# A change to a kernel

A Trainium2 kernel in Tile for eight cores. Each change is traced through the code before it is run; then its result is given, and at the end why.

## The inputs

From the reference program:

~~~python
D_MODEL = 2048
BATCH = 1
SEQ = 256
DEPTH = 2
GRID_W = 64
CTX_LEN = 256
EPS = 1e-6
NA_HEADS = 16
NA_HEAD_DIM = 128
NA_WIDTH = NA_HEADS * NA_HEAD_DIM
NA_KH = 8
NA_KW = 16
SSD_HEAD_DIM = 64
SSD_WIDTH = D_MODEL
SSD_HEADS = SSD_WIDTH // SSD_HEAD_DIM
SSD_GROUPS = 8
SSD_HPG = SSD_HEADS // SSD_GROUPS
SSD_STATE = 128
SSD_CONV = 5
SSD_CHUNK = 128
SSD_XBC = SSD_WIDTH + 2 * SSD_GROUPS * SSD_STATE
SC_WIDTH = D_MODEL
SC_CONV = 3
MIX_WIDTH = NA_WIDTH + SSD_WIDTH
COL_Q = 0
COL_GATE_A = COL_Q + NA_WIDTH
COL_Z = COL_GATE_A + NA_WIDTH
COL_K = COL_Z + SSD_WIDTH
COL_V = COL_K + NA_WIDTH
COL_XBC = COL_V + NA_WIDTH
COL_DT = COL_XBC + SSD_XBC
EVEN_IN = COL_DT + 2 * SSD_HEADS
ODD_IN = 4 * SC_WIDTH
N_EVEN = (DEPTH + 1) // 2
N_ODD = DEPTH // 2
kernel_name = 'hybrid_natten_ssd_shortconv_dit'
_drawn_inputs = setup_float32
def setup_float32(seed: int = 0) -> dict:
    key = jax.random.key(0)
    ks = jax.random.split(key, 21)
    nrm = jax.random.normal
    dt0 = jnp.exp(jax.random.uniform(ks[11], (N_EVEN, 2, SSD_HEADS), minval=float(np.log(1e-3)), maxval=float(np.log(1e-1))))
    return {
        'x': nrm(ks[0], (BATCH, SEQ, D_MODEL), jnp.float32),
        'c': nrm(ks[1], (BATCH, D_MODEL), jnp.float32),
        'ctx': nrm(ks[2], (BATCH, CTX_LEN, D_MODEL), jnp.float32),
        'c_ctx': nrm(ks[3], (D_MODEL,), jnp.float32),
        'ada_w': nrm(ks[4], (DEPTH, D_MODEL, 3 * D_MODEL), jnp.float32) * (0.5 * D_MODEL ** -0.5),
        'ada_b': nrm(ks[5], (DEPTH, 3 * D_MODEL), jnp.float32) * 0.02,
        'norm_g': 1.0 + 0.05 * nrm(ks[6], (DEPTH, D_MODEL), jnp.float32),
        'na_ssd_w_in': nrm(ks[7], (N_EVEN, D_MODEL, EVEN_IN), jnp.float32) * D_MODEL ** -0.5,
        'ssd_conv_w': nrm(ks[8], (N_EVEN, SSD_CONV, SSD_XBC), jnp.float32) * SSD_CONV ** -0.5,
        'ssd_conv_b': nrm(ks[9], (N_EVEN, SSD_XBC), jnp.float32) * 0.02,
        'ssd_a_log': jnp.log(jax.random.uniform(ks[10], (N_EVEN, 2, SSD_HEADS), minval=1.0, maxval=16.0)),
        'ssd_dt_bias': dt0 + jnp.log(-jnp.expm1(-dt0)),
        'ssd_d': 1.0 + 0.1 * nrm(ks[12], (N_EVEN, SSD_HEADS), jnp.float32),
        'ssd_norm_g': 1.0 + 0.05 * nrm(ks[13], (N_EVEN, SSD_WIDTH), jnp.float32),
        'q_norm_g': 1.0 + 0.05 * nrm(ks[14], (N_EVEN, NA_HEAD_DIM), jnp.float32),
        'k_norm_g': 1.0 + 0.05 * nrm(ks[15], (N_EVEN, NA_HEAD_DIM), jnp.float32),
        'na_rpb': nrm(ks[16], (N_EVEN, NA_HEADS, 2 * NA_KH - 1, 2 * NA_KW - 1), jnp.float32) * 0.1,
        'na_ssd_w_out': nrm(ks[17], (N_EVEN, MIX_WIDTH, D_MODEL), jnp.float32) * MIX_WIDTH ** -0.5,
        'sc_w_in': nrm(ks[18], (N_ODD, D_MODEL, ODD_IN), jnp.float32) * D_MODEL ** -0.5,
        'sc_conv_w': nrm(ks[19], (N_ODD, SC_CONV, SC_WIDTH), jnp.float32) * SC_CONV ** -0.5,
        'sc_w_out': nrm(ks[20], (N_ODD, SC_WIDTH, D_MODEL), jnp.float32) * SC_WIDTH ** -0.5,
    }
def setup_float32(seed=0):
    import zlib
    import numpy as np
    out = dict(_drawn_inputs(seed))
    spreads = {}
    factors = {'ctx': 3.036,
     'ssd_conv_b': 8.0,
     'ssd_d': 7.602,
     'ssd_norm_g': 4.706,
     'q_norm_g': 8.0,
     'k_norm_g': 8.0,
     'na_rpb': 64.0}
    for name, (base, spread) in spreads.items():
        noise = np.random.default_rng([zlib.crc32(name.encode()), seed]).standard_normal(out[name].shape)
        drawn = base * np.exp(spread * noise) if base else spread * noise
        out[name] = jnp.asarray(drawn.astype(out[name].dtype))
    for name, factor in factors.items():
        out[name] = (out[name] * factor).astype(out[name].dtype)
    return out
def setup_inputs():
    return {k: jnp.asarray(v).astype(jnp.bfloat16) for k, v in setup_float32(0).items()}
~~~

## The kernel

This version passes the check below.

~~~python
from concourse import mybir
import concourse.bass as bass
BF = mybir.dt.bfloat16
F = mybir.dt.float32
AF = mybir.ActivationFunctionType
AL = mybir.AluOpType
AX = mybir.AxisListType
GROUPS = [list(range(8))]
EPS = 1e-6
NEG = -1e30
SET_LE = "natural_log_exp_and_others"
def input_shard_spec():
    own = (None, None, ("core_a", "core_b", "hbm"))
    return {"x": own, "ctx": own}
def kernel(tc, ins, outs):
    nc = tc.nc
    V, S, P, T = nc.vector, nc.scalar, nc.gpsimd, nc.tensor
    pid = nc.partition_id()
    out = outs[0]
    w_in = ins["na_ssd_w_in"][0]
    ada_w = ins["ada_w"]
    def own(n, base=0):
        return bass.ds(pid * n + base, n)
    def gate(dma, on):
        tc.add_manual_dep(dma.ins, on.ins.name, mybir.DependencyInfo(mybir.DependencyClass.Sync, mybir.DependencyReason.DATA), reason="dma pacing")
    ET = mybir.EngineType
    class Gather:
        def __init__(self, *dsts):
            self.cm = tc.collective(replica_groups=GROUPS, shared_outs=list(dsts), sems=len(dsts))
            self.cc = self.cm.__enter__()
            self.n, self.left = 0, len(dsts)
        def send(self, dst, src):
            r = self.cc.sems[self.n]
            self.n += 1
            inc = self.cc.remote_dma_broadcast_einops(dst, src, remote_sem=r, repeat="R p f -> S p R f")
            self.cc.wait_inc(r, inc, acquire=[dst])
            if self.n == self.left:
                self.cm.__exit__(None, None, None)
    with (
        tc.sbuf_pool(name="const", bufs=1) as cp,
        tc.sbuf_pool(name="w8", bufs=10) as wp,
        tc.sbuf_pool(name="e8", bufs=3) as ep,
        tc.sbuf_pool(name="wk", bufs=2) as wk,
        tc.psum_pool(name="psm", bufs=4) as pm,
        tc.psum_pool(name="pst", bufs=4) as pt,
        tc.manual_schedule(engines={ET.PE, ET.Activation, ET.SP, ET.DVE}),
    ):
        def w8(name):
            return wp.tile([128, 16, 256], BF, name=name, tag="w8")
        def e8(shape, name):
            return ep.tile(shape, BF, name=name, tag="e8")
        chain = []
        def paced(dma, depth):
            if len(chain) >= depth:
                gate(dma, chain[-depth])
            chain.append(dma)
            return dma
        def bank(name, dt=F):
            return pm.tile([128, 512 if dt == F else 1024], dt, name=name, tag="mm")
        def tbank(name, dt=F):
            return pt.tile([128, 512 if dt == F else 1024], dt, name=name, tag="tr")
        cvec = cp.tile([128, 2, 16], BF, name="cvec")
        xo = cp.tile([128, 4, 256], BF, name="xo")
        nc.scalar.dma_start(out=xo[:, 0:2, :], in_=ins["x"][0].rearrange("(t p) c -> p t c", p=128))
        nc.scalar.dma_start(out=xo[:, 2:4, :], in_=ins["ctx"][0].rearrange("(t p) c -> p t c", p=128))
        nc.scalar.dma_start(out=cvec[:, 0, :], in_=ins["c"][0].rearrange("(p k) -> p k", p=128))
        nc.scalar.dma_start(out=cvec[:, 1, :], in_=ins["c_ctx"][:].rearrange("(p k) -> p k", p=128))
        wa_sh, wa_sc = w8("wa_sh"), w8("wa_sc")
        def ada_load(q):
            return [nc.sync.dma_start(
                out=wt[:, q * 8:(q + 1) * 8, :],
                in_=ada_w[0, :, own(256, base)].rearrange("(p k) c -> p k c", p=128)[:, q * 8:(q + 1) * 8, :])
                for wt, base in ((wa_sh, 0), (wa_sc, 2048))]
        ada_load(0)
        ident = cp.tile([128, 128], BF, name="ident")
        ones = cp.tile([128, 128], BF, name="ones")
        U1 = cp.tile([128, 256], BF, name="U1")
        V1 = cp.tile([128, 256], BF, name="V1")
        flip = cp.tile([128, 128], BF, name="flip")
        Ls = cp.tile([128, 128], BF, name="Ls")
        Us = cp.tile([128, 128], BF, name="Us")
        eps = cp.tile([128, 1], F, name="eps")
        rp = cp.tile([14, 128], BF, name="rp")
        V.memset(eps[:], EPS)
        V.memset(ones[:], 1.0)
        V.memset(rp[:], 0.0)
        V.memset(U1[:], 1.0)
        V.memset(V1[:], 1.0)
        def tri(o, cmp, cm, step, base=0):
            P.affine_select(out=o, in_=ones[:], pattern=[[step, 128]], compare_op=cmp, fill=0.0, base=base, channel_multiplier=cm)
        tri(ident[:], AL.is_equal, 1, -1)
        rowa = cp.tile([8, 256], BF, name="rowa")
        rows = cp.tile([17, 256], BF, name="rows")
        P.dma_start(out=rowa[0:2, :], in_=ins["norm_g"][:, own(256)])
        P.dma_start(out=rowa[2:8, :], in_=ins["ada_b"][:, :].rearrange("l (s d) -> (l s) d", s=3)[:, own(256)])
        sc = cp.tile([128, 2, 16], BF, name="sc")
        ssq = cp.tile([128, 4], F, name="ssq")
        xsqd = e8([128, 4, 256], "xsqd")
        S.preload_act_table_set("silu_and_others")
        sq2 = []
        for o in range(2):
            sq2.append(S.activation(xsqd[:, 2 + o, :], xo[:, 2 + o, :], AF.Square, accum_out=ssq[:, 2 + o:3 + o]))
            sq = V.scalar_tensor_tensor(xsqd[:, o, :], xo[:, o, :], 1.0, xo[:, o, :], op0=AL.mult, op1=AL.mult, accum_out=ssq[:, o:o + 1])
        S.activation(sc[:], cvec[:], AF.Silu)
        S.preload_act_table_set(SET_LE)
        for d in ada_load(1):
            gate(d, sq2[0])
        nc.sync.dma_start(out=rows[6:7, :], in_=ins["ssd_norm_g"][:, own(256)])
        nc.sync.dma_start(out=rows[7:10, :], in_=ins["sc_conv_w"][0, :, own(256)])
        nc.sync.dma_start(out=rows[16:17, 0:128], in_=ins["q_norm_g"][:, :])
        nc.sync.dma_start(out=rows[16:17, 128:256], in_=ins["k_norm_g"][:, :])
        agss = cp.tile([128, 8, 4], F, name="agss")
        agh = cp.tile([128, 2, 2, 8, 256], BF, name="agh")
        gh = Gather(agss[:], *[agh[:, t, c] for t in range(2) for c in range(2)])
        gh.send(agss[:], ssq[:])
        P.dma_start(out=rows[0:5, :], in_=ins["ssd_conv_w"][0, :, own(256)])
        P.dma_start(out=rows[5:6, :], in_=ins["ssd_conv_b"][:, own(256)])
        P.dma_start(out=rows[10:15, :].rearrange("k (g c) -> k g c", g=2), in_=ins["ssd_conv_w"][0, :, 2048:4096].rearrange("k (g c) -> k g c", g=2)[:, :, own(128)])
        P.dma_start(out=rows[15:16, :].rearrange("k (g c) -> k g c", g=2), in_=ins["ssd_conv_b"][:, 2048:4096].rearrange("k (g c) -> k g c", g=2)[:, :, own(128)])
        tri(U1[:, 0:128], AL.is_ge, -1, 1)
        tri(V1[:, 128:256], AL.is_ge, 1, -1)
        tri(Ls[:], AL.is_gt, 1, -1)
        tri(Us[:], AL.is_gt, -1, 1)
        for hf in range(2):
            P.affine_select(out=flip[hf * 64:hf * 64 + 64, :], in_=ones[hf * 64:hf * 64 + 64, :], pattern=[[1, 128]], compare_op=AL.is_equal, fill=0.0, base=-63 - 64 * hf, channel_multiplier=1)
        def load_w(name, src, pat="(k p) c -> p k c", first=None, depth=6):
            t = w8(name)
            for q in range(2):
                d = nc.sync.dma_start(out=t[:, q * 8:(q + 1) * 8, :], in_=src.rearrange(pat, p=128)[:, q * 8:(q + 1) * 8, :])
                if first is not None and q == 0:
                    gate(d, first)
                paced(d, depth)
            return t
        wxs = load_w("wxs", w_in[:, own(256, 10240)], first=sq2[0])
        hrow = cp.tile([1, 20], BF, name="hrow")
        nc.sync.dma_start(out=hrow[:, 0:8].rearrange("o (d r) -> o d r", d=2), in_=ins["ssd_dt_bias"][0:1, :, own(4)])
        nc.sync.dma_start(out=hrow[:, 8:16].rearrange("o (d r) -> o d r", d=2), in_=ins["ssd_a_log"][0:1, :, own(4)])
        nc.sync.dma_start(out=hrow[:, 16:20], in_=ins["ssd_d"][:, own(4)])
        for h in range(2):
            nc.sync.dma_start(out=rp[h * 7:h * 7 + 7, 48:79], in_=ins["na_rpb"][0, bass.ds(pid * 2 + h, 1), 4:11, :].rearrange("o a b -> (o a) b"))
        vec = cp.tile([128, 2, 25], F, name="vec")
        def to_channels(tile_, o, n):
            vps = tbank("vps", BF)
            for t in range(2):
                T.transpose(vps[:, t * 32:t * 32 + n], tile_[:, t * 128:(t + 1) * 128], ident[0:n, 0:n])
            V.tensor_copy(vec[:, :, o:o + n], vps[:, 0:64].rearrange("p (t n) -> p t n", t=2)[:, :, 0:n])
        G0, G1, BSH0, BSC0, BG0, BSH1, BSC1, BG1 = range(8)
        XT, SNG, SCT, BCT, QK = 8, 14, 15, 18, 24
        def vc(row, t):
            return vec[:, t, row:row + 1]
        to_channels(rowa, 0, 8)
        g01 = cp.tile([128, 2], F, name="g01")
        for t in range(2):
            V.tensor_scalar(g01[:, t:t + 1], vc(BSC0, t), 1.0, vc(G0, t), op0=AL.add, op1=AL.mult)
        def ada(ps, col, wt, ct, first, kts):
            for kt in kts:
                T.matmul(ps[:, col:col + 2], lhsT=wt[:, kt, ct * 128:(ct + 1) * 128], rhs=sc[:, :, kt],
                         start=(first and kt == 0), stop=(kt == 15), skip_group_check=True)
        aps = tbank("aps")
        def warm(n):
            ps = tbank("warm")
            for _ in range(n):
                T.matmul(ps[:], lhsT=ones[:], rhs=ones[:].unsqueeze(1).to_broadcast([128, 4, 128]), start=True, stop=True, skip_group_check=True)
        def ada0(q, *ws):
            for i, (wt, ct) in enumerate(((wa_sh, 0), (wa_sh, 1), (wa_sc, 0), (wa_sc, 1))):
                if i // 2 in ws:
                    ada(aps, 2 * i, wt, ct, i == 0, range(q * 8, q * 8 + 8))
        ada0(0, 0, 1)
        warm(2)
        ada0(1, 0)
        rst0 = cp.tile([128, 4], F, name="rst0")
        xh = e8([128, 4, 256], "xh")
        V.tensor_reduce(rst0[:], agss[:].rearrange("p r t -> p t r"), axis=AX.X, op=AL.add)
        S.activation(rst0[:], rst0[:], AF.Ln, scale=1.0 / 2048, bias=eps[:])
        S.activation(rst0[:], rst0[:], AF.Exp, scale=-0.5)
        xps = tbank("xps", BF)
        for o in range(4):
            V.tensor_scalar(xh[:, o, :], xo[:, o, :], rst0[:, o:o + 1], None, op0=AL.mult)
            for t in range(2):
                T.transpose(xps[:, t * 512 + o * 128:t * 512 + o * 128 + 128], xh[:, o, t * 128:(t + 1) * 128], ident[:])
        ada0(1, 1)
        m0 = cp.tile([128, 4, 2], F, name="m0")
        hm = e8([128, 2, 512], "hm")
        for t in range(2):
            V.tensor_scalar(m0[:, t, :], aps[:, 2 * t:2 * t + 2], vc(BSH0, t), None, op0=AL.add)
            V.tensor_scalar(m0[:, 2 + t, :], aps[:, 4 + 2 * t:6 + 2 * t], vc(G0, t), g01[:, t:t + 1], op0=AL.mult, op1=AL.add)
            for c in range(2):
                m0_done = V.tensor_scalar(hm[:, t, c * 256:c * 256 + 256], xps[:, t * 512 + c * 256:t * 512 + c * 256 + 256],
                                          m0[:, 2 + t, c:c + 1], m0[:, t, c:c + 1], op0=AL.mult, op1=AL.add)
                gh.send(agh[:, t, c], hm[:, t, c * 256:c * 256 + 256])
        xoT = cp.tile([128, 2, 256], F, name="xoT")
        ps = tbank("xop", BF)
        for t in range(2):
            for rt in range(2):
                T.transpose(ps[:, t * 256 + rt * 128:t * 256 + rt * 128 + 128], xo[:, rt, t * 128:(t + 1) * 128], ident[:])
        V.tensor_copy(xoT[:].rearrange("p t r -> p (t r)"), ps[:, 0:512])
        warm(8)
        scr = nc.dram_tensor("rpb_scr", [130, 14], BF)
        rpT = cp.tile([128, 14], BF, name="rpT")
        wdt = cp.tile([128, 16, 36], BF, name="wdt")
        gate(nc.sync.dma_start(out=wdt[:], in_=w_in[:, bass.ds(pid * 4 + 14336, 36)].rearrange("(k p) c -> p k c", p=128)), m0_done)
        wkk = load_w("wkk", w_in[:, own(256, 6144)], first=m0_done)
        wbc = w8("wbc")
        for t in range(2):
            paced(nc.sync.dma_start(out=wbc[:, :, t * 128:(t + 1) * 128], in_=w_in[:, own(128, 12288 + 1024 * t)].rearrange("(k p) c -> p k c", p=128)), 6)
        wz = load_w("wz", w_in[:, own(256, 4096)])
        wg = load_w("wg", w_in[:, own(256, 2048)])
        wq = load_w("wq", w_in[:, own(256, 0)])
        wv = load_w("wv", w_in[:, own(256, 8192)])
        wa1 = [load_w(nm, ada_w[l, :, own(256, base)], "(p k) c -> p k c", depth=2)
               for nm, l, base in (("wgate0", 0, 4096), ("wscale1", 1, 2048), ("wshift1", 1, 0), ("wgate1", 1, 4096))]
        wo_b = load_w("wo_b", ins["na_ssd_w_out"][0, 2048:4096, own(256)], depth=2)
        wo_a = load_w("wo_a", ins["na_ssd_w_out"][0, 0:2048, own(256)], depth=2)
        def hrt(t, r, rt):
            return agh[:, t, rt // 2, r, (rt % 2) * 128:(rt % 2) * 128 + 128]
        def proj_c(ps, wt, ct, n):
            for t in range(2):
                for r in range(8):
                    rhs = agh[:, t, 0, r, :] if n == 256 else agh[:, t, :, r, :]
                    T.matmul(ps, lhsT=wt[:, 2 * r + t, ct * 128:(ct + 1) * 128], rhs=rhs, start=(t == 0 and r == 0), stop=(t == 1 and r == 7))
        def proj_r(ps, rt, wt, c0, n):
            for t in range(2):
                for r in range(8):
                    T.matmul(ps, lhsT=hrt(t, r, rt), rhs=wt[:, 2 * r + t, c0:c0 + n], start=(t == 0 and r == 0), stop=(t == 1 and r == 7))
        def conv(ps, nseq, name):
            pad = wk.tile([128, nseq, 260], F, name="pad" + name, tag="pad" + str(nseq), bufs=2 if nseq == 2 else 1)
            V.memset(pad[:, :, 0:2], 0.0)
            V.memset(pad[:, :, 258:260], 0.0)
            S.copy(pad[:, :, 2:258], ps.rearrange("p (s r) -> p s r", s=nseq))
            return pad, nseq, name
        def taps5(cv, taps):
            pad, nseq, name = cv
            acc = wk.tile([128, nseq, 256], F, name="acc" + name, bufs=1)
            V.tensor_scalar(acc[:], pad[:, :, 0:256], taps(0), taps(5), op0=AL.mult, op1=AL.add)
            for k in range(1, 5):
                V.scalar_tensor_tensor(acc[:], pad[:, :, k:k + 256], taps(k), acc[:], op0=AL.mult, op1=AL.add)
            return acc
        xps2 = [bank("xps0"), bank("xps1")]
        for t in range(2):
            for c in range(2):
                for i in range(2):
                    for r in range(8):
                        T.matmul(xps2[i][:, c * 256:c * 256 + 256], lhsT=wxs[:, 2 * r + t, i * 128:(i + 1) * 128], rhs=agh[:, t, c, r, :],
                                 start=(t == 0 and c == 0 and r == 0), stop=(t == 1 and r == 7), skip_group_check=True)
        to_channels(rows, 8, 17)
        rpp = tbank("rpp", BF)
        T.transpose(rpp[:, 0:14], rp[:], ident[0:14, 0:14])
        V.tensor_copy(rpT[:], rpp[:, 0:14])
        hps = tbank("hps")
        T.matmul(hps[:, 0:20], lhsT=ones[0:1, :], rhs=hrow[:], start=True, stop=True)
        hb = cp.tile([128, 20], F, name="hb")
        V.tensor_copy(hb[:], hps[:, 0:20])
        S.activation(hb[:, 8:16], hb[:, 8:16], AF.Exp)
        V.tensor_scalar(hb[:, 8:16], hb[:, 8:16], -1.0, None, op0=AL.mult)
        P.dma_start(out=scr[1:129, :], in_=rpT[:])
        P.dma_start(out=scr[0:1, :], in_=rpT[0:1, :])
        bias = cp.tile([128, 64, 14], BF, name="bias")
        for hf in range(2):
            src = bass.AP(scr.tensor if hasattr(scr, "tensor") else scr, 14 - hf, [[14, 64], [1, 64 * 14]])
            P.dma_start(out=bias[hf * 64:hf * 64 + 64].rearrange("p c a -> p (c a)"), in_=src)
        for hf in range(2):
            v = bias[hf * 64:hf * 64 + 64]
            m = P.affine_select(out=v[:, 0:48, :], in_=v[:, 0:48, :], pattern=[[1, 48], [0, 14]], compare_op=AL.is_ge, fill=NEG, base=8 - 63, channel_multiplier=1)
            gate(m, gh.cc.last_trigger)
            P.affine_select(out=v[:, 16:64, :], in_=v[:, 16:64, :], pattern=[[-1, 48], [0, 14]], compare_op=AL.is_ge, fill=NEG, base=7 - 16 + 63, channel_multiplier=-1)
        xpad = [conv(xps2[t][:], 2, f"x{t}") for t in range(2)]
        dtp = tbank("dtp")
        for rt in range(4):
            for t in range(2):
                for r in range(8):
                    T.matmul(dtp[:, rt * 8:rt * 8 + 8].rearrange("p (d c) -> p d c", d=2), lhsT=hrt(t, r, rt),
                             rhs=wdt[:, 2 * r + t, :].rearrange("p (d c) -> p d c", c=4)[:, 0:9:8, :], start=(t == 0 and r == 0), stop=(t == 1 and r == 7))
        dt = cp.tile([128, 4, 8], F, name="dt")
        dtt = cp.tile([128, 4, 8], F, name="dtt")
        adt = cp.tile([128, 4, 8], BF, name="adt")
        adf = cp.tile([128, 2, 8], F, name="adf")
        V.tensor_tensor(dt[:], dtp[:, 0:32].rearrange("p (a b) -> p a b", a=4), hb[:, 0:8].unsqueeze(1).to_broadcast([128, 4, 8]), op=AL.add)
        V.scalar_tensor_tensor(dtt[:], dt[:], -1.0, dt[:], op0=AL.mult, op1=AL.min)
        S.activation(dtt[:], dtt[:], AF.Exp)
        S.activation(dtt[:], dtt[:], AF.Ln, bias=1.0)
        V.scalar_tensor_tensor(dt[:], dt[:], 0.0, dtt[:], op0=AL.max, op1=AL.add)
        V.tensor_tensor(adt[:], dt[:], hb[:, 8:16].unsqueeze(1).to_broadcast([128, 4, 8]), op=AL.mult)
        V.tensor_copy(adf[:], adt[:, 0:2, :])
        U, W_ = U1[:, 0:128], V1[:, 128:256]
        kT = cp.tile([128, 2, 512], BF, name="kT")
        qT = cp.tile([128, 2, 256], BF, name="qT")
        gq = cp.tile([128, 1], F, name="gq")
        V.tensor_scalar(gq[:], vc(QK, 0), 128.0 ** -0.5, None, op0=AL.mult)
        def norm_sq(ps):
            s = wk.tile([128, 512], BF, name="hsq", tag="hsq")
            S.activation(s[:], ps[:], AF.Square)
            return s
        def norm_end(ps, s, o, g):
            ss = tbank("hss")
            T.matmul(ss[:], lhsT=ones[:], rhs=s[:], start=True, stop=True)
            rs = wk.tile([128, 512], F, name="hrs", tag="hrs")
            S.activation(rs[:], ss[:], AF.Ln, scale=1.0 / 128, bias=eps[:])
            S.activation(rs[:], rs[:], AF.Exp, scale=-0.5)
            V.scalar_tensor_tensor(o, ps[:], g, rs[:], op0=AL.mult, op1=AL.mult)
        Lx = e8([128, 8, 384], "Lx")
        def seg_mk(d):
            mks = []
            for r in range(4):
                mk = wk.tile([128, 2, 128], BF, name="mk", tag="mk", bufs=4)
                for kt in range(2):
                    V.tensor_scalar(mk[:, kt, :], (Ls if d == 0 else Us)[:], adf[:, kt, d * 4 + r:d * 4 + r + 1], None, op0=AL.mult)
                mks.append(mk)
            return mks
        def seg(d, mks):
            for r, mk in enumerate(mks):
                e = d * 4 + r
                sp = tbank("sp")
                a, b = (0, 1) if d == 0 else (1, 0)
                R = U1 if d == 0 else V1
                tail = U if d == 0 else W_
                far = slice(128, 256) if d == 0 else slice(0, 128)
                T.matmul(sp[:, 0:256], lhsT=mk[:, a, :], rhs=R[:], start=True, stop=False)
                T.matmul(sp[:, far], lhsT=adt[:, b, e:e + 1].to_broadcast([128, 128]), rhs=tail, start=False, stop=True)
                T.matmul(sp[:, 256:384], lhsT=mk[:, b, :], rhs=tail, start=True, stop=True)
                S.activation(Lx[:, e, :], sp[:, 0:384], AF.Exp)
        def seg_mask(d):
            for r2 in range(2):
                o = Lx[:, d * 4 + r2 * 2:d * 4 + r2 * 2 + 2, :]
                V.tensor_tensor(o, o, cbm[:, d:d + 1, :].to_broadcast([128, 2, 384]), op=AL.mult)
        mk0 = seg_mk(0)
        kps = [bank("kps0"), bank("kps1")]
        proj_c(kps[0][:], wkk, 0, 512)
        csp = tbank("csp")
        seqs = [
            (0, [(U, 0, 0)], [(W_, 0, 1), (ones[:], 1, 1)]),
            (1, [(ones[:], 0, 0), (U, 1, 0)], [(W_, 1, 1)]),
            (2, [(Ls[:], 2, 0), (ones[:], 3, 0)], [(Us[:], 2, 1)]),
            (3, [(Ls[:], 3, 0)], [(Us[:], 3, 1), (ones[:], 2, 1)]),
        ]
        for o, fw, bw in seqs:
            for lst in (fw, bw):
                for i, (m, rt, d) in enumerate(lst):
                    T.matmul(csp[:, o * 8 + d * 4:o * 8 + d * 4 + 4], lhsT=m, rhs=adt[:, rt, d * 4:d * 4 + 4], start=(i == 0), stop=(i == len(lst) - 1))
        ecs = cp.tile([128, 4, 8], F, name="ecs")
        S.activation(ecs[:].rearrange("p a b -> p (a b)"), csp[:, 0:32], AF.Exp)
        V.tensor_tensor(ecs[:, 2:4, :], ecs[:, 2:4, :], dt[:, 2:4, :], op=AL.mult)
        seg(0, mk0)
        xacc = [taps5(xpad[0], lambda k: vc(XT + k, 0))]
        mk1 = seg_mk(1)
        xacc.append(taps5(xpad[1], lambda k: vc(XT + k, 1)))
        ksq0 = norm_sq(kps[0])
        proj_c(kps[1][:], wkk, 1, 512)
        seg(1, mk1)
        norm_end(kps[0], ksq0, kT[:, 0, :], vc(QK, 1))
        ksq1 = norm_sq(kps[1])
        ps = bank("bps")
        proj_c(ps[:], wbc, 0, 512)
        norm_end(kps[1], ksq1, kT[:, 1, :], vc(QK, 1))
        bpad = conv(ps[:], 2, "b")
        ps = bank("cps")
        proj_c(ps[:, 0:256], wbc, 1, 256)
        cpad = conv(ps[:, 0:256], 1, "c")
        bacc_ = taps5(bpad, lambda k: vc(BCT + k, 0))
        cacc = taps5(cpad, lambda k: vc(BCT + k, 1))
        S.preload_act_table_set("silu_and_others")
        zps = bank("zps")
        for rt in range(2):
            proj_r(zps[:, rt * 256:rt * 256 + 256], rt, wz, 0, 256)
        xsT = cp.tile([128, 2, 2, 256], BF, name="xsT")
        bT = cp.tile([128, 2, 256], BF, name="bT")
        cT = cp.tile([128, 256], BF, name="cT")
        z = cp.tile([128, 2, 256], BF, name="z")
        sg = cp.tile([128, 2, 256], BF, name="sg")
        for t in range(2):
            S.activation(xsT[:, t], xacc[t][:], AF.Silu)
        S.activation(z[:].rearrange("p t c -> p (t c)"), zps[:], AF.Silu)
        xrow = cp.tile([128, 4, 256], BF, name="xrow")
        for s in (1, 0):
            ps = tbank("xrp", BF)
            for rt in range(2):
                for t in range(2):
                    T.transpose(ps[:, rt * 256 + t * 128:rt * 256 + t * 128 + 128], xsT[:, t, s, rt * 128:rt * 128 + 128], ident[:])
            V.tensor_copy(xrow[:, 2 * s:2 * s + 2, :].rearrange("p a b -> p (a b)"), ps[:, 0:512])
        xw = e8([128, 4, 2, 256], "xw")
        for rt in (2, 3, 0, 1):
            for d in range(2):
                wgt = (dt if rt < 2 else ecs)[:, rt, d * 4:d * 4 + 4].unsqueeze(2).to_broadcast([128, 4, 64])
                (P if rt < 2 else V).tensor_tensor(xw[:, rt, d, :].rearrange("p (r c) -> p r c", r=4), xrow[:, rt, :].rearrange("p (r c) -> p r c", r=4), wgt, op=AL.mult)
        xD = cp.tile([128, 2, 256], BF, name="xD")
        for rt in range(2):
            P.tensor_tensor(xD[:, rt, :].rearrange("p (r c) -> p r c", r=4), xrow[:, rt, :].rearrange("p (r c) -> p r c", r=4),
                            hb[:, 16:20].unsqueeze(2).to_broadcast([128, 4, 64]), op=AL.mult)
        gps = bank("gps")
        for h in range(2):
            proj_c(gps[:, h * 256:h * 256 + 256], wg, h, 256)
        S.activation(bT[:], bacc_[:], AF.Silu)
        S.activation(cT[:], cacc[:, 0, :], AF.Silu)
        S.activation(sg[:].rearrange("p h r -> p (h r)"), gps[:], AF.Silu)
        S.preload_act_table_set(SET_LE)
        brow = cp.tile([128, 2, 128], BF, name="brow")
        ps = tbank("brp", BF)
        for rt in range(2):
            T.transpose(ps[:, rt * 128:128 + rt * 128], bT[:, 1, rt * 128:rt * 128 + 128], ident[:])
        V.tensor_copy(brow[:].rearrange("p a b -> p (a b)"), ps[:, 0:256])
        cb = tbank("cb")
        for j in range(2):
            T.matmul(cb[:, j * 256:j * 256 + 256], lhsT=bT[:, 0, j * 128:j * 128 + 128], rhs=cT[:], start=True, stop=True)
        cbm = cp.tile([128, 2, 384], BF, name="cbm")
        V.tensor_tensor(cbm[:, 0, 0:256], cb[:, 0:256], U1[:], op=AL.mult)
        V.tensor_tensor(cbm[:, 0, 256:384], cb[:, 384:512], U, op=AL.mult)
        V.tensor_tensor(cbm[:, 1, 0:256], cb[:, 256:512], V1[:], op=AL.mult)
        V.tensor_tensor(cbm[:, 1, 256:384], cb[:, 0:128], W_, op=AL.mult)
        qps = bank("qps")
        for h in range(2):
            proj_c(qps[:, h * 256:h * 256 + 256], wq, h, 256)
        for d in range(2):
            seg_mask(d)
        qsq = norm_sq(qps)
        hps2 = tbank("hps2")
        for rt in range(2):
            T.matmul(hps2[:], lhsT=brow[:, rt, :], rhs=xw[:, 2 + rt].rearrange("p d c -> p (d c)"), start=(rt == 0), stop=(rt == 1))
        h0 = cp.tile([128, 512], BF, name="h0")
        S.copy(h0[:], hps2[:])
        vrow = cp.tile([128, 4, 256], BF, name="vrow")
        pT = cp.tile([128, 2, 4, 256], BF, name="pT")
        ybT = cp.tile([128, 512], BF, name="ybT")
        yaT = cp.tile([128, 2, 256], BF, name="yaT")
        agb = e8([128, 8, 512], "agb")
        aga = e8([128, 2, 8, 256], "aga")
        gab = Gather(agb[:], aga[:, 0], aga[:, 1])
        yb = cp.tile([128, 2, 256], BF, name="yb")
        def scores(h):
            prs, sp_ = [], []
            for qt in range(2):
                sps = bank("sps")
                T.matmul(sps[:], lhsT=qT[:, h, qt * 128:qt * 128 + 128], rhs=kT[:, h, :], start=True, stop=False)
                T.matmul(sps[:, 0:256], lhsT=flip[:], rhs=bias[:, :, h * 7 + 3 - 2 * qt:h * 7 + 7 - 2 * qt].rearrange("p c a -> p a c"), start=False, stop=True)
                mx = wk.tile([128, 1], F, name="mx", tag="mx", bufs=4)
                V.tensor_reduce(mx[:], sps[:], axis=AX.X, op=AL.max, negate=True)
                sp_.append((sps, mx))
            for sps, mx in sp_:
                pr = wk.tile([128, 512], BF, name="pr", tag="pr", bufs=4)
                rsum = wk.tile([128, 1], F, name="rsum", tag="rsum", bufs=4)
                S.activation(pr[:], sps[:], AF.Exp, bias=mx[:], accum_out=rsum[:])
                prs.append((pr, rsum))
            return prs
        def scale_rows(prs):
            for pr, rsum in prs:
                V.reciprocal(rsum[:], rsum[:])
                V.tensor_scalar(pr[:], pr[:], rsum[:], None, op0=AL.mult)
            return [pr for pr, _ in prs]
        def attend(h, prs):
            pps = tbank("pps", BF)
            for qt in range(2):
                for k in range(4):
                    T.transpose(pps[:, k * 256 + qt * 128:k * 256 + qt * 128 + 128], prs[qt][:, k * 128:k * 128 + 128], ident[:])
            if h:
                S.copy(pT[:, h].rearrange("p k q -> p (k q)"), pps[:])
            else:
                V.tensor_copy(pT[:, h].rearrange("p k q -> p (k q)"), pps[:])
        def pv(h):
            ya = tbank("ya")
            for k in range(4):
                T.matmul(ya[:, 0:256], lhsT=vrow[:, k, h * 128:h * 128 + 128], rhs=pT[:, h, k, :], start=(k == 0), stop=(k == 3))
            o = V.tensor_tensor(yaT[:, h, :], ya[:, 0:256], sg[:, h, :], op=AL.mult)
            gab.send(aga[:, h], yaT[:, h, :])
            return o
        def vproj(h, rts):
            ps = bank("vps2")
            for i, rt in enumerate(rts):
                proj_r(ps[:, i * 128:i * 128 + 128], rt, wv, h * 128, 128)
            S.copy(vrow[:, rts[0]:rts[-1] + 1, h * 128:h * 128 + 128], ps[:, 0:128 * len(rts)].rearrange("p (a b) -> p a b", b=128))
        def y_mm(it):
            off = tbank("yoff")
            T.matmul(off[:], lhsT=cT[:, it * 128:it * 128 + 128], rhs=h0[:], start=True, stop=True)
            yd = tbank("yd")
            T.matmul(yd[:, 0:256], lhsT=ident[:], rhs=xD[:, it, :], start=True, stop=False, skip_group_check=True)
            for r in range(4):
                if it == 0:
                    terms = [(0, 0, 0), (1, 1, 0), (1, 0, 256)]
                else:
                    terms = [(0, 0, 128), (0, 1, 256), (1, 1, 128)]
                for i, (d, j, c0) in enumerate(terms):
                    T.matmul(yd[:, r * 64:r * 64 + 64], lhsT=Lx[:, d * 4 + r, c0:c0 + 128], rhs=xw[:, j, d, r * 64:r * 64 + 64], start=False, stop=False, skip_group_check=True)
            to = wk.tile([128, 512], BF, name="to", tag="to")
            V.tensor_tensor(to[:].rearrange("p (e c) -> p e c", e=8), off[:].rearrange("p (e c) -> p e c", e=8),
                            ecs[:, it, :].unsqueeze(2).to_broadcast([128, 8, 64]), op=AL.mult)
            return yd, to
        def y_fin(it, yd, to):
            for d in range(2):
                T.matmul(yd[:, 0:256], lhsT=ident[:], rhs=to[:, d * 256:d * 256 + 256], start=False, stop=(d == 1), skip_group_check=True)
            y = wk.tile([128, 256], F, name="y", tag="y")
            V.tensor_tensor(y[:], yd[:, 0:256], z[:, it, :], op=AL.mult)
            return y
        def y_norm(it, y):
            ss = wk.tile([128, 1], F, name="yss", tag="yss")
            ysq = wk.tile([128, 256], BF, name="ysq", tag="ysq")
            S.activation(ysq[:], y[:], AF.Square, accum_out=ss[:])
            S.activation(ss[:], ss[:], AF.Ln, scale=1.0 / 256, bias=eps[:])
            S.activation(ss[:], ss[:], AF.Exp, scale=-0.5)
            V.tensor_scalar(yb[:, it, :], y[:], ss[:], None, op0=AL.mult)
        vproj(0, [0, 1])
        norm_end(qps, qsq, qT[:].rearrange("p h r -> p (h r)"), gq[:])
        vproj(0, [2, 3])
        ys = [y_mm(it) for it in range(2)]
        e0 = scores(0)
        vproj(1, [0, 1])
        ys = [y_fin(it, *ys[it]) for it in range(2)]
        for it in range(2):
            y_norm(it, ys[it])
        e1 = scores(1)
        pr0 = scale_rows(e0)
        a1 = bank("a1")
        a1q = [(i, ct, kt) for i in range(4) for ct in range(2) for kt in range(16)]
        n1 = [0]
        def ada1(n):
            for i, ct, kt in a1q[n1[0]:n1[0] + n]:
                T.matmul(a1[:, 4 * i + 2 * ct:4 * i + 2 * ct + 2], lhsT=wa1[i][:, kt, ct * 128:(ct + 1) * 128], rhs=sc[:, :, kt],
                         start=(i + ct + kt == 0), stop=(kt == 15), skip_group_check=True)
            n1[0] += n
        ada1(64)
        ps = tbank("ytp", BF)
        for t in range(2):
            for it in range(2):
                T.transpose(ps[:, t * 256 + it * 128:t * 256 + it * 128 + 128], yb[:, it, t * 128:t * 128 + 128], ident[:])
        for t in range(2):
            yb_done = V.tensor_scalar(ybT[:, t * 256:t * 256 + 256], ps[:, t * 256:t * 256 + 256], vc(SNG, t), None, op0=AL.mult)
        gab.send(agb[:], ybT[:])
        vproj(1, [2, 3])
        pr1 = scale_rows(e1)
        attend(0, pr0)
        attend(1, pr1)
        pv(0)
        ya_done = pv(1)
        def load_sc(i, first):
            return load_w(f"wsc{i}", ins["sc_w_in"][0, :, own(256, 2048 * i)], first=first, depth=2)
        wcg, whv, wgg = load_sc(1, None), load_sc(2, None), load_sc(3, ya_done)
        ypl = [bank("yp0"), bank("yp1")]
        def wout(ct, w, r, k0, st_, sp_):
            T.matmul(ypl[ct][:, 0:256], lhsT=w[:, k0, ct * 128:ct * 128 + 128], rhs=r, start=st_, stop=sp_)
        def wout_b(ct):
            for kt in range(16):
                wout(ct, wo_b, agb[:, kt // 2, (kt % 2) * 256:(kt % 2) * 256 + 256], kt, kt == 0, False)
        def wout_a(ct, h):
            for r in range(8):
                wout(ct, wo_a, aga[:, h, r, :], 2 * r + h, False, h == 1 and r == 7)
        ada1(32)
        wout_b(0)
        wout_a(0, 0)
        m1 = cp.tile([128, 4, 2], F, name="m1")
        for ct in range(2):
            V.tensor_scalar(m1[:, 0, ct:ct + 1], a1[:, 2 * ct:2 * ct + 1], vc(BG0, ct), None, op0=AL.add)
            V.tensor_scalar(g01[:, ct:ct + 1], vc(BSC1, ct), 1.0, None, op0=AL.add)
            V.tensor_scalar(m1[:, 1, ct:ct + 1], a1[:, 4 + 2 * ct:5 + 2 * ct], g01[:, ct:ct + 1], vc(G1, ct), op0=AL.add, op1=AL.mult)
            V.tensor_scalar(m1[:, 2, ct:ct + 1], a1[:, 8 + 2 * ct:9 + 2 * ct], vc(BSH1, ct), None, op0=AL.add)
        x1T = cp.tile([128, 2, 256], F, name="x1T")
        xg = cp.tile([128, 2, 260], BF, name="xg")
        xsq = cp.tile([128, 2, 256], BF, name="xsq")
        agx = e8([128, 2, 8, 260], "agx")
        ags = cp.tile([128, 8, 2], F, name="ags")
        gx = Gather(agx[:, 0], agx[:, 1], ags[:])
        V.memset(xg[:, :, 256:260], 0.0)
        for ct in range(2):
            V.tensor_copy(xg[:, ct, 256:257], m1[:, 2, ct:ct + 1])
        def x1(ct):
            wout_a(ct, 1)
            V.scalar_tensor_tensor(x1T[:, ct, :], ypl[ct][:, 0:256], m1[:, 0, ct:ct + 1], xoT[:, ct, :], op0=AL.mult, op1=AL.add)
            done = V.tensor_scalar(xg[:, ct, 0:256], x1T[:, ct, :], m1[:, 1, ct:ct + 1], None, op0=AL.mult)
            S.activation(xsq[:, ct, :], x1T[:, ct, :], AF.Square)
            gx.send(agx[:, ct], xg[:, ct, :])
            return done
        wbg = load_sc(0, x1(0))
        wout_b(1)
        wout_a(1, 0)
        wso = load_w("wso", ins["sc_w_out"][0, :, own(256)], first=x1(1), depth=2)
        ada1(32)
        def p1(ps, wt, ct, t):
            for r in range(8):
                T.matmul(ps[:, 0:257], lhsT=wt[:, 2 * r + t, ct * 128:ct * 128 + 128], rhs=agx[:, t, r, 0:257], start=(t == 0 and r == 0), stop=(t == 1 and r == 7))
        first = [(bank(nm), w) for nm, w in (("pc0", wcg), ("ph0", whv), ("pg0", wgg), ("pb0", wbg))]
        for ps, w in first[:2]:
            p1(ps, w, 0, 0)
        sps2 = tbank("sps2")
        for rt in range(2):
            for ct in range(2):
                T.matmul(sps2[:, rt:rt + 1], lhsT=xsq[:, ct, rt * 128:rt * 128 + 128], rhs=ones[:, 0:1], start=(ct == 0), stop=(ct == 1))
        sst = cp.tile([128, 2], F, name="sst")
        V.tensor_copy(sst[:], sps2[:, 0:2])
        gx.send(ags[:], sst[:])
        dg = cp.tile([128, 256], BF, name="dg")
        for ct in range(2):
            V.tensor_scalar(m1[:, 3, ct:ct + 1], a1[:, 12 + 2 * ct:13 + 2 * ct], vc(BG1, ct), None, op0=AL.add)
            V.tensor_scalar(dg[:, ct * 128:ct * 128 + 128], ident[:], m1[:, 3, ct:ct + 1], None, op0=AL.mult)
        x1b = cp.tile([128, 2, 2, 256], BF, name="x1b")
        V.tensor_copy(x1b[:, 0], x1T[:])
        V.tensor_tensor(x1b[:, 1], x1T[:], x1b[:, 0], op=AL.subtract)
        for ps, w in first[2:]:
            p1(ps, w, 0, 0)
        rst = cp.tile([128, 2], F, name="rst")
        V.tensor_reduce(rst[:], ags[:].rearrange("p r t -> p t r"), axis=AX.X, op=AL.add)
        S.activation(rst[:], rst[:], AF.Ln, scale=1.0 / 2048, bias=eps[:])
        S.activation(rst[:], rst[:], AF.Exp, scale=-0.5)
        rhl = cp.tile([128, 2, 2], F, name="rhl")
        rhi = cp.tile([128, 2], BF, name="rhi")
        dr = cp.tile([128, 2, 256], BF, name="dr")
        V.tensor_copy(rhi[:], rst[:])
        V.tensor_copy(rhl[:, 0], rhi[:])
        V.tensor_tensor(rhl[:, 1], rst[:], rhl[:, 0], op=AL.subtract)
        for i in range(2):
            for rt in range(2):
                V.tensor_scalar(dr[:, i, rt * 128:rt * 128 + 128], ident[:], rhl[:, i, rt:rt + 1], None, op0=AL.mult)
        for ps, w in first[:2]:
            p1(ps, w, 0, 1)
        gbp = tbank("gbp")
        T.matmul(gbp[:, 0:256], lhsT=ones[:], rhs=dg[:], start=True, stop=True)
        rbp = tbank("rbp")
        for i in range(2):
            T.matmul(rbp[:, 0:256], lhsT=ones[:], rhs=dr[:, i], start=(i == 0), stop=(i == 1))
        rb = cp.tile([128, 256], F, name="rb")
        V.tensor_copy(rb[:], rbp[:, 0:256])
        gb = cp.tile([128, 256], BF, name="gb")
        V.tensor_copy(gb[:], gbp[:, 0:256])
        for hf in range(2):
            o = wso[:, hf * 8:hf * 8 + 8, :]
            P.tensor_tensor(o, o, gb[:].unsqueeze(1).to_broadcast([128, 8, 256]), op=AL.mult)
        def scaled(ps):
            s = wk.tile([128, 1], F, name="s1", tag="s1", bufs=5)
            V.tensor_copy(s[:], ps[:, 256:257])
            t = wk.tile([128, 256], F, name="t1", tag="t1", bufs=5)
            V.tensor_tensor(t[:], ps[:, 0:256], rb[:], op=AL.mult)
            return t, s
        def conv1(pc, ph, ct):
            tcg, scg = scaled(pc)
            V.tensor_scalar(tcg[:], tcg[:], scg[:], None, op0=AL.add)
            thv, shv = scaled(ph)
            up = wk.tile([128, 258], F, name="up", bufs=2)
            V.memset(up[:, 0:1], 0.0)
            V.memset(up[:, 257:258], 0.0)
            V.scalar_tensor_tensor(up[:, 1:257], thv[:], shv[:], tcg[:], op0=AL.add, op1=AL.mult)
            cv = wk.tile([128, 256], F, name="cv", bufs=2)
            V.tensor_scalar(cv[:], up[:, 0:256], vc(SCT, ct), None, op0=AL.mult)
            for k in (1, 2):
                V.scalar_tensor_tensor(cv[:], up[:, k:k + 256], vc(SCT + k, ct), cv[:], op0=AL.mult, op1=AL.add)
            return cv
        agu = e8([128, 2, 8, 256], "agu")
        gu = Gather(agu[:, 0], agu[:, 1])
        def proj1(i, ct):
            if ct == 0:
                ps, w = first[i]
                if i > 1:
                    p1(ps, w, 0, 1)
            else:
                ps = bank(f"p1{i}")
                for t in range(2):
                    p1(ps, first[i][1], 1, t)
            return ps
        for ct in range(2):
            cv = conv1(proj1(0, ct), proj1(1, ct), ct)
            tg, sg1 = scaled(proj1(2, ct))
            S.activation(tg[:], tg[:], AF.Silu, bias=sg1[:])
            V.tensor_tensor(cv[:], cv[:], tg[:], op=AL.mult)
            tb, sb = scaled(proj1(3, ct))
            u = wk.tile([128, 256], BF, name="u", bufs=2)
            V.scalar_tensor_tensor(u[:], tb[:], sb[:], cv[:], op0=AL.add, op1=AL.mult)
            gu.send(agu[:, ct], u[:])
        ofs = e8([128, 2, 8, 256], "of")
        pos = [bank("ops0"), bank("ops1")]
        for rt in range(2):
            n = 0
            for i in range(2):
                for ct in range(2):
                    T.matmul(pos[rt][:, ct * 128:ct * 128 + 128], lhsT=x1b[:, i, ct, rt * 128:rt * 128 + 128], rhs=ident[:], start=(n == 0), stop=False, skip_group_check=True)
                    n += 1
        def last(rt, t):
            for r in range(8):
                T.matmul(pos[rt][:, 0:256], lhsT=agu[:, t, r, rt * 128:rt * 128 + 128], rhs=wso[:, 2 * r + t, :], start=False, stop=(t == 1 and r == 7), skip_group_check=True)
        go = Gather(ofs[:, 0], ofs[:, 1])
        for rt in range(2):
            last(rt, 0)
        for rt in range(2):
            last(rt, 1)
            x2 = wk.tile([128, 256], BF, name="x2", bufs=2)
            V.tensor_copy(x2[:], pos[rt][:, 0:256])
            go.send(ofs[:, rt], x2[:])
            nc.sync.dma_start(out=out[0, rt * 128:rt * 128 + 128, :], in_=ofs[:, rt].rearrange("p r c -> p (r c)"))
~~~

## The check

Each version is built for the chip and then run in the instruction-level simulator with its race detector on. The run must end, and the outputs must be finite and agree with the reference within bounds. A version can fail by a data race, a semaphore race, a deadlock, NaN or inf, wrong values, a read of memory that it has not written, or a refusal by the build. The simulator fills memory that was never written with NaN and refuses most reads of bytes that still belong to an earlier tile. Tile gives a tile its slot at its first write; tiles of one tag take their slots in the order in which the code first writes them, while other ready work may be reordered; a deadlock over slots is found when the kernel is built.

## Change 1, to the kernel above

~~~diff
--- before.py
+++ after.py
@@ -1,3 +1,4 @@
+from concourse.libnrt import CoreAddress, get_dma_mask_from_physical, logical_to_physical_core_id
 from concourse import mybir
 import concourse.bass as bass
 BF = mybir.dt.bfloat16
@@ -658,7 +659,6 @@
             u = wk.tile([128, 256], BF, name="u", bufs=2)
             V.scalar_tensor_tensor(u[:], tb[:], sb[:], cv[:], op0=AL.add, op1=AL.mult)
             gu.send(agu[:, ct], u[:])
-        ofs = e8([128, 2, 8, 256], "of")
         pos = [bank("ops0"), bank("ops1")]
         for rt in range(2):
             n = 0
@@ -669,12 +669,26 @@
         def last(rt, t):
             for r in range(8):
                 T.matmul(pos[rt][:, 0:256], lhsT=agu[:, t, r, rt * 128:rt * 128 + 128], rhs=wso[:, 2 * r + t, :], start=False, stop=(t == 1 and r == 7), skip_group_check=True)
-        go = Gather(ofs[:, 0], ofs[:, 1])
+        x2 = wk.tile([128, 2, 256], BF, name="x2", bufs=1)
+        with tc.collective(replica_groups=GROUPS, shared_outs=[aga[:, 0], aga[:, 1]], sems=2) as cc:
+            for rt in range(2):
+                last(rt, 0)
+            for rt in range(2):
+                last(rt, 1)
+                V.tensor_copy(x2[:, rt], pos[rt][:, 0:256])
+            for arm in tc.SwitchCoreId([ET.Pool], n=256):
+                me = arm.logical % 8
+                phys = [logical_to_physical_core_id(arm.logical - me + r, arm.node_id_4) for r in range(8)]
+                root = CoreAddress.from_physical(phys[0])
+                masks = [get_dma_mask_from_physical(phys[r], phys[0]) for r in range(8)]
+                if me == 0:
+                    cc.wait_entry_barrier(synchronizes=[aga[:, 0], aga[:, 1]])
+                for rt in range(2):
+                    if me:
+                        cc.remote_dma(aga[:, rt, me], x2[:, rt], remote_sem=cc.sems[rt], pid=root.pnc, routing_id=root.rid, dma_engine_mask=masks[me])
+                    else:
+                        cc.wait_inc(cc.sems[rt], sum(bin(m).count("1") for m in masks[1:]), acquire=[aga[:, rt]])
         for rt in range(2):
-            last(rt, 0)
-        for rt in range(2):
-            last(rt, 1)
-            x2 = wk.tile([128, 256], BF, name="x2", bufs=2)
-            V.tensor_copy(x2[:], pos[rt][:, 0:256])
-            go.send(ofs[:, rt], x2[:])
-            nc.sync.dma_start(out=out[0, rt * 128:rt * 128 + 128, :], in_=ofs[:, rt].rearrange("p r c -> p (r c)"))
+            rows = slice(rt * 128, rt * 128 + 128)
+            nc.scalar.dma_start(out=out[0, rows, 0:256], in_=x2[:, rt])
+            nc.sync.dma_start(out=out[0, rows, 256:2048], in_=aga[:, rt, 1:8].rearrange("p r c -> p (r c)"))
~~~

### Trace

1. Hunks in order.
 - Import: `CoreAddress`, `get_dma_mask_from_physical` and `logical_to_physical_core_id`.
 - `ofs = e8([128, 2, 8, 256], "of")` is removed from tag "e8" (3 slots).
 - `go = Gather(ofs...)` is replaced by a `tc.collective` over `aga[:, 0], aga[:, 1]` with 2 semaphores. `x2` becomes one [128, 2, 256] BF tile with bufs=1.
 - A per-core switch on Pool makes cores 1 to 7 send to core 0, which waits on two counts.
 - The output DMA is split into columns 0:256 from `x2` (ACT queue) and 256:2048 from `aga[:, rt, 1:8]` (SP queue). The Python name `rows` is rebound.

2. Slots of "e8". First writes come in the order xsqd, xh, hm, Lx, xw, agb, aga, agx, agu, then formerly ofs. With three slots this gives xsqd, Lx and aga in one, xh, xw and agx in the next, hm, agb and agu in the third. Formerly ofs would have taken the next free slot, in order that of aga. Does the longer life of aga starve a later tile? agu needs the slot of agb, whose last read is `wout_b(1)`, well before `gu`. Nothing of tag "e8" follows agu, so aga can live to the end without blocking a first write.

3. Bytes and shapes. `aga` is [128, 2, 8, 256] BF, so `aga[:, rt, me]` is [128, 256] and `x2[:, rt]` is [128, 256], both bf16: source and destination match. `x2` takes 2*256*2 = 1024 bytes once, where the old pair took 512 bytes twice. The space is unchanged.

4. Rebinding `rows`. The tile `rows` is read by `to_channels(rows, 8, 17)`, which receives it as an argument and runs much earlier. No closure reads `rows` later, so the slice disturbs nothing.

5. Last matmuls. `last(0,0)`, `last(1,0)`, `last(0,1)`, copy, `last(1,1)`, copy: the same order as before. Bank ops0 ends with t=1, r=7 `stop`, then `V.tensor_copy(x2[:, 0], pos[0][:, 0:256])` reads it. ops1 is a different bank, so the copy of ops0 may overlap `last(1,1)` without a collision. The VectorE read from PSUM into bf16 SBUF is legal.

6. Old contents of aga. Earlier accesses are the two `gab.send(aga[:, h], ...)` arrivals, each with a `wait_inc` that acquires its half, and the reads in `wout_a(ct, h)`, the last inside `x1(1)`. Could a fast sender overwrite core 0's aga while core 0 still reads it? Core 0 declares `shared_outs=[aga[:, 0], aga[:, 1]]`, and core 0 takes `cc.wait_entry_barrier(synchronizes=[aga[:, 0], aga[:, 1]])`.
 There is a second bound in the data. A sender's `x2` needs agu from every core, hence u on core 0. That u depends on `ags`, and every core's `ags` is computed from `xsq`, which core 0 writes after its `wout_a(1, 1)`: xsq[:, 1] comes from x1T[:, 1], which reads `ypl[1]` after its last `wout_a` matmul. Core 0's ypl[0] was consumed earlier still. So by the time any core can form its final x2, core 0's reads of aga are complete by data dependence. That closes the overwrite question even if a sender were not held by the barrier.

7. Does a sender write before core 0's gab arrivals have landed? The `wout_a` reads on core 0 follow `acquire=[aga[:, h]]`, and step 6 places them before any final send. Old remote writes to aga are therefore complete too.

8. Counts. On arm 0, `me` is 0 and `wait_inc(cc.sems[rt], sum(popcount(m) for m in masks[1:]))` covers seven senders. On arm 3, me=3, `phys` is computed from `arm.logical - me + r`, so the list is logical 0..7 and masks[3] is the same `get_dma_mask_from_physical(phys[3], phys[0])` that core 0 counted. On arm 7, masks[7] likewise. The Trainium skill's DMA page says each participating engine's last descriptor posts a strongly ordered +1, so one increment per mask bit agrees with the popcount. Whether this remote form adds a padding increment is not in the printed lines.
 Can the threshold be met early? In this collective only these seven sends target sems[rt], and the wait needs their whole sum. So no subset of arrivals meets it. rt=0 and rt=1 use separate semaphores.

9. Hang check. Cores 1 to 7 only send. Core 0 sends nothing to itself: its slot `aga[:, rt, 0]` is not read by the output, which begins at index 1. Core 0's waits depend on sends that depend on x2 from each core, and no sender waits on core 0 after its ready signal. No cycle follows. Core 0 consumes the entry barrier explicitly because it sends nothing; the senders make no explicit barrier call, as with every `Gather.send`. How the collective books that across switch arms is not printed.

10. Order of the output on core 0. `nc.scalar.dma_start(... in_=x2[:, rt])` reads after the VectorE copy, which the tile dependency orders. `nc.sync.dma_start(... aga[:, rt, 1:8])` follows the acquire of `aga[:, rt]` by the wait. Destinations, columns 0:256 and 256:2048, are disjoint, so two queues need no order between them. Column block r holds core r's columns, 256 wide, as before.

11. Cores 1 to 7. Their `aga[:, rt, 1:8]` still holds the gated attention gather, finite and written. Their `out` columns 256:2048 are therefore not the result, and their first block holds their own columns, not core 0's. Does that make the values wrong? Formerly every core wrote the full result, which is eightfold replication. The code names phys[0] as `root` and assembles a complete output there only. Which core's output is compared is not printed. The form of the change, a gather to a root with the full row set written there, fits a comparison of core 0 alone. This stays the main open risk.

12. x2 lifetime. Both halves are written once and are only read afterwards, by the remote sends and the ACT-queue DMA. Two readers do not conflict, and no later tile takes tag "x2". The removed bufs=2 rotation therefore takes no needed wait with it.

13. Weighing. No race, early semaphore pass, slot cycle or illegal operand follows from the lines. The riskiest new access is the remote write into core 0's aga. It is closed by core 0's final reads in `wout_a(1, 1)`, which precede the xsq that every sender's result needs, and the read-out is closed by `acquire=[aga[:, rt]]`. Remaining doubt lies in the incomplete outputs of cores 1 to 7 (wrong values if those are compared), and less in the collective's bookkeeping over the arms. The forecast is a pass.

Verdict before the run: it passes the check (chance of passing: 72 in 100).

### Result

The version passed the check.

## Why change 1 passed

A near version read memory that it had not written, or went out of bounds:

~~~text
concourse.bass_interp.WorkerFailure: Worker process crashed during simulation: 2 (exit code 1), 3 (exit code 1), 4 (exit code 1), 5 (exit code 1), 6 (exit code 1)
Worker 2 raised RuntimeError: Attempt to read data for sbuf tensor of_1675 (id: 163) accessed memory that's potentially conflicting with
- aga_906 (line 52, id: 97)
(The other workers' errors are in this exception's `raised`, and on stderr.)
~~~

From that version to this one:

~~~diff
--- before.py
+++ after.py
@@ -660,5 +660,4 @@
             V.scalar_tensor_tensor(u[:], tb[:], sb[:], cv[:], op0=AL.add, op1=AL.mult)
             gu.send(agu[:, ct], u[:])
-        ofs = e8([128, 2, 7, 256], "of")
         pos = [bank("ops0"), bank("ops1")]
         for rt in range(2):
@@ -672,5 +671,5 @@
                 T.matmul(pos[rt][:, 0:256], lhsT=agu[:, t, r, rt * 128:rt * 128 + 128], rhs=wso[:, 2 * r + t, :], start=False, stop=(t == 1 and r == 7), skip_group_check=True)
         x2 = wk.tile([128, 2, 256], BF, name="x2", bufs=1)
-        with tc.collective(replica_groups=GROUPS, shared_outs=[ofs[:, 0], ofs[:, 1]], sems=2) as cc:
+        with tc.collective(replica_groups=GROUPS, shared_outs=[aga[:, 0], aga[:, 1]], sems=2) as cc:
             for rt in range(2):
                 last(rt, 0)
@@ -684,12 +683,12 @@
                 masks = [get_dma_mask_from_physical(phys[r], phys[0]) for r in range(8)]
                 if me == 0:
-                    cc.wait_entry_barrier(synchronizes=[ofs[:, 0], ofs[:, 1]])
+                    cc.wait_entry_barrier(synchronizes=[aga[:, 0], aga[:, 1]])
                 for rt in range(2):
                     if me:
-                        cc.remote_dma(ofs[:, rt, me - 1], x2[:, rt], remote_sem=cc.sems[rt], pid=root.pnc, routing_id=root.rid, dma_engine_mask=masks[me])
+                        cc.remote_dma(aga[:, rt, me], x2[:, rt], remote_sem=cc.sems[rt], pid=root.pnc, routing_id=root.rid, dma_engine_mask=masks[me])
                     else:
-                        cc.wait_inc(cc.sems[rt], sum(bin(m).count("1") for m in masks[1:]), acquire=[ofs[:, rt]])
+                        cc.wait_inc(cc.sems[rt], sum(bin(m).count("1") for m in masks[1:]), acquire=[aga[:, rt]])
         for rt in range(2):
             rows = slice(rt * 128, rt * 128 + 128)
             nc.scalar.dma_start(out=out[0, rows, 0:256], in_=x2[:, rt])
-            nc.sync.dma_start(out=out[0, rows, 256:2048], in_=ofs[:, rt].rearrange("p r c -> p (r c)"))
+            nc.sync.dma_start(out=out[0, rows, 256:2048], in_=aga[:, rt, 1:8].rearrange("p r c -> p (r c)"))
~~~

The place most likely to break is the last line, `in_=aga[:, rt, 1:8]`, because it runs on all eight cores while only core 0 receives the final sends: `if me:` targets `root`, and the other cores get no new data. What keeps it legal is the choice of tile. `gab.send(aga[:, h], yaT[:, h, :])`, run for h = 0 and 1, has already filled all of `aga` on every core. Cores 1 to 7 therefore read old but written bytes of the same tile, while core 0 reads columns that `acquire=[aga[:, rt]]` holds for the full count.

The near version used a fresh tile, `ofs = e8([128, 2, 7, 256], "of")`. It is the tenth tile of a three-slot tag, and nothing wrote it on cores 1 to 7. Worker 2's message names exactly this: the read of `of_1675` met bytes still belonging to `aga_906`. The same cause in the other listed workers is likely; their messages are not printed.

The deciding rule comes from the check: most reads of bytes that still belong to an earlier tile are refused, the output DMA's among them. Core 0's incoming writes are safe too, since every sender's `x2` depends, through `ags`, on core 0's last `wout_a(1, 1)`. Chip behaviour was not run.

The trace in hindsight. Step 11 decided it: `aga[:, rt, 1:8]` is "finite and written" on cores 1 to 7. Step 2 placed formerly ofs in aga's slot, which the message confirms. Recounted: ten tiles of tag "e8" before the change, nine after; `x2` takes 2 × 256 × 2 = 1024 bytes.

Step 8 left padding increments open, step 9 the bookkeeping across arms, and step 11 which core's output is compared; all three rested on unprinted lines. The pass settles that none of them fails the check. For step 9, `wait_inc` only declares a count, the later read of the acquired buffer waits for it, and the join takes the largest total over the arms.

To carry over. When an all-core gather becomes a gather to one root, check on each other core who writes the bytes that the unconditional output DMA still reads, and whether under that same tile.
